# A change to a kernel

A Trainium2 kernel in raw Bass. Each change is traced through the code before it is run; then its result is given, and at the end why.

## The inputs

From the reference program:

~~~python
D_MODEL = 1024
BATCH = 1
SEQ = 256
DEPTH = 1
HEAD_DIM = 64
BLK = 128
NEG_INF = -1e30
SWA_WINDOW = 128
A_Q_HEADS = 4
A_KV_HEADS = 2
A_GROUP = A_Q_HEADS // A_KV_HEADS
A_COLS = (A_Q_HEADS + 2 * A_KV_HEADS) * HEAD_DIM
DILATED_PAIRS = ((128, 1), (512, 4), (2048, 16))
B_N_GROUPS = len(DILATED_PAIRS)
B_HEADS_PER_GROUP = 4
B_HEADS = B_N_GROUPS * B_HEADS_PER_GROUP
B_COLS = 3 * B_HEADS * HEAD_DIM
SEQ_ALIGN = BLK * max(d for _, d in DILATED_PAIRS)
C_HEADS = 8
C_NOPE = 64
C_ROPE = 32
C_V = 64
Q_LORA = 256
KV_LORA = 128
ROPE_THETA = 10000.0
C_COLS = Q_LORA + KV_LORA + C_ROPE
N_IN = A_COLS + B_COLS + C_COLS
D_MIX = A_Q_HEADS * HEAD_DIM + B_HEADS_PER_GROUP * HEAD_DIM + C_HEADS * C_V
N_BUCKETS = 32
MAX_DISTANCE = 2048
N_BIAS_HEADS = A_Q_HEADS + B_HEADS
N_GROUPS = 4
EXPERTS_PER_GROUP = 8
N_EXPERTS = N_GROUPS * EXPERTS_PER_GROUP
TOP_K = 2
D_EXPERT = 256
ROW_BLK = 256
DEEPNORM_ALPHA = (2 * DEPTH) ** 0.25
DEEPNORM_BETA = (8 * DEPTH) ** -0.25
def setup_inputs(seed=0):
    out = dict(first_inputs(seed))
    for name, value in second_inputs(seed + 1).items():
        if name != "x":
            out[name + "_2"] = value
    return out
def setup_inputs(seed=0):
    import zlib
    import numpy as np
    out = dict(_drawn_inputs(seed))
    spreads = {}
    factors = {'sinks': 7.357,
     'rel_bias': 2.99,
     'mla_q_norm': 4.641,
     'b_route_group': 4.45,
     'gqa_q_norm_2': 8.0,
     'gqa_k_norm_2': 8.0,
     'mem_norm_2': 8.0,
     'diff_lambda_2': 2.882,
     'diff_subln_2': 8.0,
     'b_route_expert': 2.982}
    for name, (base, spread) in spreads.items():
        noise = np.random.default_rng([zlib.crc32(name.encode()), seed]).standard_normal(out[name].shape)
        drawn = base * np.exp(spread * noise) if base else spread * noise
        out[name] = __import__('jax').numpy.asarray(drawn.astype(out[name].dtype))
    for name, factor in factors.items():
        out[name] = (out[name] * factor).astype(out[name].dtype)
    return out
~~~

## The kernel

This version passes the check below. Parts that the changes do not touch are left out, as marked.

~~~python
import math
from contextlib import ExitStack
import numpy as np
import concourse.bass as bass
from concourse import mybir
F32 = mybir.dt.float32
BF16 = mybir.dt.bfloat16
F32R = mybir.dt.float32r
I32 = mybir.dt.int32
ALU = mybir.AluOpType
ACT = mybir.ActivationFunctionType
X = mybir.AxisListType.X
P = 128
T = 256
D = 1024
KC = D // P
COLS = 256
SLOT = KC * COLS
RING = 12
# ... lines 20 to 22 left out
A_HEADS, B_HEADS, B_GROUPS, C_HEADS = 4, 4, 3, 8
# ... lines 24 to 27 left out
A_COLS, B_COLS = 512, 2304
# ... lines 29 to 32 left out
EXPERTS = GROUPS * PER_GROUP
# ... lines 34 to 36 left out
AT_ONCE = 4
PLACES = P // AT_ONCE
BUNCHES = EXPERTS // AT_ONCE
ROUNDS = T // PLACES
ABSENT = -1024.0
LAYERS = 2
# ... lines 43 to 50 left out
CONST = {}
# ... lines 52 to 56 left out
def constants():
# ... lines 58 to 92 left out
    for g, dil in enumerate(DILATIONS):
        at = A_HEADS + g * B_HEADS
# ... lines 95 to 97 left out
ITEMS = (["c_q", "c_kv", "a_q", "a_kv"]
         + [f"b_{x}{g}" for g in range(B_GROUPS) for x in "qkv"]
         + [f"w_out{s}" for s in range(4)])
FIRST_EXPERT = len(ITEMS)
# ... lines 102 to 120 stand in the diff
MIXERS_RING = 5
MEM_AT = 3
PIECES = {f"bunch{b}_{k}": 2 for b in range(BUNCHES) for k in range(GATE_UP)}
def slot_of(n):
    if n < FIRST_EXPERT:
        return n % MIXERS_RING
    return EXPERT_SLOTS[n - FIRST_EXPERT] if n < FIRST2 else (n - FIRST2) % MIXERS_RING
def bunch_item(b, j):
    return FIRST_EXPERT + PER_BUNCH * b + j
def all_loaded(n):
    return 16 * sum(PIECES.get(ITEMS[m], 1) for m in range(n + 1) if slot_of(m) == slot_of(n))
TAKEN_BY_DVE = ("bias", "xt2", "y1", "logit", "logitT", "rank", "swap")
Y_ORDER = ((0, 0), (0, 1), (1, 0), (1, 1), (2, 0), (3, 0), (2, 1), (3, 1))
def schedule():
    turns = []
    jobs = [("xt", k) for k in range(4)] + [("bias",), ("cnat", 0), ("cnat", 1), ("vec",)]
    jobs += [("tile1", n) for n in range(4)]
    jobs += [("ct",), ("tile1", 4), ("ckt",), ("avn",), ("cq", 0, 0), ("cq", 0, 1), ("cq", 1, 0), ("cq", 1, 1)]
    jobs += [("tile1", 5)] + [("ck", k) for k in range(4)] + [("cv", 0), ("cv", 1)]
    jobs += [("tile1", 10)] + [("cqt", k) for k in range(4)] + [("tile1", 11)]
# ... lines 141 to 143 left out
        fill += [("tile1", 4 + 2 * g), ("tile1", 5 + 2 * g), ("tile1", 10 + 2 * g), ("tile1", 11 + 2 * g),
                 ("bv", g, 0), ("bv", g, 1)]
    steps = [("A", 0, h) for h in range(A_HEADS)] + [("C", 0, h) for h in range(C_HEADS)]
    for n, s in enumerate(steps):
        turns.append((fill[n:n + 1], s))
    for h in range(B_HEADS):
        turns.append((fill[12 + h:13 + h], ("B", 0, h)))
    turns += [([], None), ([], None)]
    jobs = [("y1", s, tt) for s, tt in Y_ORDER]
    jobs += [("x1t", k) for k in range(4)] + [("logit",), ("logitT",), ("rank",)]
# ... lines 154 to 161 stand in the diff
                jobs.append(("swap", l, n - 1))
        turns.append((jobs, None))
        steps = ([("D", l, h) for h in range(D_HEADS)] + [("G", l, h) for h in range(G_HEADS)]
                 + [("M", l, h) for h in range(M_HEADS)])
        tiles = [[6, 7], [8, 15], [16, 12], [13], [14], [17, 9], [18], [20], [19], [10], [22], [21], [23], [11], [], []]
        before, behind = ([[] for _ in range(len(steps) + 2)] for _ in range(2))
        before[0].append(("swap", l, 5))
        for n, own in enumerate(tiles):
            for t in own:
                if 12 <= t <= 15:
                    behind[n + 1].append(("hsq", l, t))
                    before[n + 2].append(("swap", l, t))
                if t in V_TILES:
# ... lines 175 to 180 stand in the diff
        turns.append(([("y2", l, s, tt) for s, tt in Y_ORDER], None))
    return turns
TURNS = schedule()
JOBS = [job for jobs, _ in TURNS for job in jobs]
JOB = {job: n for n, job in enumerate(JOBS)}
# ... lines 186 to 188 left out
STEPS = [s for _, s in TURNS if isinstance(s, tuple)]
STEP = {s: n for n, s in enumerate(STEPS)}
S_JOBS = {"A": 1, "B": 3, "C": 1, "D": 2, "G": 1, "M": 1}
T_JOBS = {"A": 1, "B": 3, "C": 1, "D": 1, "G": 1, "M": 1}
# ... lines 193 to 197 left out
    return STEPS[step] in (("A", 0, 0), ("D", 0, 0), ("D", 1, 0))
def outputs_together():
    groups = []
    for n, (kind, l, h) in enumerate(STEPS):
        if kind != "B" and h % 2:
            groups[-1].append(n)
        else:
            groups.append([n])
    return groups
OUTS = outputs_together()
OUT_OF = {n: g for g, steps in enumerate(OUTS) for n in steps}
LAST_OUT_1 = OUT_OF[STEP[("B", 0, B_HEADS - 1)]] + 1
# ... lines 210 to 215 stand in the diff
    if kind == "cnat":
        return ["c_q", "c_kv"]
    if kind == "tile1":
        n = job[1]
        return ["a_q"] if n < 2 else ["a_kv"] if n < 4 else [f"b_q{(n - 4) // 2}"] if n < 10 else [f"b_k{(n - 10) // 2}"]
    if kind == "bv":
# ... lines 222 to 226 left out
    if kind == "tile2":
# ... lines 228 to 236 left out
A_Q_TILES = (("tile1", 0), ("tile1", 1))
OF_TILES, OF_ITEMS = ("tile1", "tile2"), ("bv", "y1", "y2")
# ... lines 239 to 251 left out
    before = [UNIT_OWNER[u - UNITS] for u, owner in enumerate(UNIT_OWNER) if owner == split and u >= UNITS]
# ... lines 253 to 256 left out
OPENING = [SPLIT[("tile1", 0)]] + [SPLIT[("tile2", l, 0)] for l in range(LAYERS)]
# ... lines 258 to 280 left out
def build(nc, ins, out):
    ctx = ExitStack()
    with ctx:
# ... lines 284 to 295 left out
        xT = sb("xT", [P, KC * T])
        mixT = sb("mixT", [P, KC * T])
        const = sb("const", [P, N_CONST])
        x_nat = sb("x_nat", [P, 2 * D])
        tiles = sb("tiles", [P, TILES2 * T])
        v_nat = sb("v_nat", [P, 2048])
        q_c = sb("q_c", [P, C_HEADS * T])
        k_c = sb("k_c", [P, C_HEADS * T])
# ... lines 304 to 317 left out
        def bank(n):
            return psum[:, n, :]
# ... lines 320 to 322 left out
        ident, swap, headsum, before = c_("ident"), c_("swap"), c_("headsum"), c_("before")
        slots = ring[:, :].rearrange("p (s k n) -> p s k n", s=RING, k=KC)
        x2 = x_nat[:, :].rearrange("p (t d) -> p t d", t=2)
# ... lines 326 to 362 left out
        mem_nat = tiles[:, 2048:4096].rearrange("p (t d) -> p t d", t=2)
        mem4 = tiles[:, 2048:4096].rearrange("p (t k q) -> p t k q", t=2, k=KC)
        memT = [bias[:, 2048 * l:2048 * l + 2048].rearrange("p (k t) -> p k t", k=KC) for l in range(LAYERS)]
        mem_k = v_c[:, :].rearrange("p (l n t) -> p l n t", l=LAYERS, n=2)
        mem_v = v_nat[:, 1024:2048].rearrange("p (l t n) -> p l t n", l=LAYERS, t=2)
        places4 = tiles[:, 0:256].rearrange("p (t e s) -> p t e s", t=2, e=AT_ONCE)
        places2 = tiles[:, 0:256].rearrange("p (t s) -> p t s", t=2)
        weighed4 = tiles[:, 256:512].rearrange("p (t e s) -> p t e s", t=2, e=AT_ONCE)
        weighed2 = tiles[:, 256:512].rearrange("p (t s) -> p t s", t=2)
        backs = [tiles[:, 512:768], tiles[:, 1536:1792]]
        gate_e = tiles[:, 768:1024]
        hidden = tiles[:, 1024:1280]
        hiddenT = tiles[:, 1280:1536].rearrange("p (k s) -> p k s", k=2)
        y_e = v_nat[:, 0:1024]
# ... lines 377 to 383 stand in the diff
        xn2 = probs[:, 0:2048].rearrange("p (t d) -> p t d", t=2)
        x4 = x_nat[:, :].rearrange("p (t k q) -> p t k q", t=2, k=KC)
        used = [0]
# ... lines 387 to 437 left out
        loaded = [sem(f"loaded{s}") for s in range(EXPERT_RING)]
# ... lines 439 to 441 left out
        table_in, bias_out, bias_in, mem_in = sem("table_in"), sem("bias_out"), sem("bias_in"), sem("mem_in")
        bias_b_in = sem("bias_b_in")
        p_ready = sem("p_ready")
        p_act, p_dve = sem("p_act"), sem("p_dve")
# ... lines 446 to 449 left out
        normed, turned, turned_out = sem("normed"), sem("turned"), sem("turned_out")
# ... lines 451 to 453 left out
        ln_var, ln_rstd, ln_done = sem("ln_var"), sem("ln_rstd"), sem("ln_done")
        route_dif, route_exp, route_m, route_x = sem("route_dif"), sem("route_exp"), sem("route_m"), sem("route_x")
        chosen_done, routed = sem("chosen_done"), sem("routed")
        placed, gathered_ready, gathered_out = sem("placed"), sem("gathered_ready"), sem("gathered_out")
        back_ready, back_out = sem("back_ready"), sem("back_out")
        gu_half = sem("gu_half")
        gu_ready, gate_exped, hidden_done = sem("gu_ready"), sem("gate_exped"), sem("hidden_done")
# ... lines 461 to 479 left out
            order = [j[2] for j in JOBS if j[0] == "tile2" and j[1] == l and j[2] in GATE_TILES]
# ... lines 481 to 486 left out
        def _(sp):
            def source(name):
# ... lines 489 to 499 left out
                if name[:2] == "b_":
                    at = A_COLS + 768 * "qkv".index(name[2]) + 256 * int(name[3])
# ... lines 502 to 505 left out
                if name[:4] == "mem_":
                    at = 256 * "kv".index(name[4])
# ... lines 508 to 513 left out
            def load(n):
                name, s = ITEMS[n], slot_of(n)
                src = source(name)
                sp.dma_start(slots[:, s, :, 0:src.shape[2]], src).then_inc(loaded[s], 16)
            def used_up(n):
                if n in LAST_SPLIT:
                    sp.wait_ge(lows, LAST_SPLIT[n] + 1)
                else:
                    sp.wait_ge(p_ready, LAST_JOB[ITEMS[n]] + 1)
# ... lines 523 to 529 left out
            def free_for_experts(n):
                k = slot_of(n)
                earlier = [m for m in range(FIRST_EXPERT, n) if slot_of(m) == k]
                if earlier:
                    sp.wait_ge(*expert_done(earlier[-1]))
                elif k < MIXERS_RING:
                    used_up(max(m for m in range(FIRST_EXPERT) if slot_of(m) == k))
                elif k < RING - 1:
                    owners = {UNIT_OWNER[u] for u in range(units_before(OPENING[1])) if u % UNITS // 2 == (k - 5) % 3}
                    sp.wait_ge(p_ready, max(max(users(n)) for n in owners) + 1)
                elif k == K_C:
                    sp.wait_ge(scores, s_first(STEP[("C", 0, C_HEADS - 1)]) + 1)
                elif k == TILES_MID:
                    sp.wait_ge(scores, s_first(STEP[("B", 0, B_HEADS - 1)]) + 3)
                elif k in (BIAS_LOW, BIAS_HIGH):
# ... lines 545 to 550 stand in the diff
                    sp.wait_ge(p_ready, JOB[("y1", 3, 1)] + 1)
            def load_expert(n):
                free_for_experts(n)
                b, j = divmod(n - FIRST_EXPERT, PER_BUNCH)
                e = b * AT_ONCE + j % AT_ONCE
                to = expert_slot(n)
                if j < GATE_UP:
                    half = j // AT_ONCE
                    for m, name in enumerate(("w_expert_gate", "w_expert_up")):
                        w = ins[name][0, e].rearrange("(p k) n -> p k n", p=P)
                        sp.dma_start(to[:, SLOT // 2 * m:SLOT // 2 * m + SLOT // 2].rearrange("p (k n) -> p k n", n=DE),
                                     w[:, 4 * half:4 * half + 4, :]).then_inc(loaded[slot_of(n)], 16)
                else:
                    sp.dma_start(to, ins["w_expert_down"][0, e].rearrange("(p k) n -> p (k n)", p=P)
                                 ).then_inc(loaded[slot_of(n)], 16)
            sp.dma_start(ident, ins["const_table"][:, 0:P]).then_inc(const_in, 16)
            sp.dma_start(x2, ins["x"][0].rearrange("(t p) d -> p t d", p=P)).then_inc(x_in, 16)
            for n in range(FIRST_EXPERT):
# ... lines 569 to 571 left out
                if n == 2:
                    sp.dma_start(const[:, P:N_CONST], ins["const_table"][:, P:N_CONST]).then_inc(const_rest_in, 16)
                    sp.wait_ge(p_dve, taken(JOB[("bias",)]))
                    sp.dma_start(bias_dram, bias_sb).then_inc(bias_out, 16)
                if n == 3:
                    sp.dma_start(w_uq, ins["w_uq"][0].rearrange("(k p) n -> p k n", p=P)).then_inc(latent_in, 16)
                    sp.dma_start(w_ukv, ins["w_ukv"][0]).then_inc(latent_in, 16)
                if n == 4:
                    sp.wait_ge(bias_out, 16)
                    sp.dma_start(bias3[:, 0:A_HEADS, :], shifted_rows(0, A_HEADS)).then_inc(bias_in, 16)
            for n in range(FIRST_EXPERT, FIRST2):
                load_expert(n)
            sp.wait_ge(routed, 1)
            some = sp.value_load(flags[0:1, 112:113], min_val=0, max_val=1)
            with sp.If(some):
                with sp.Fori(0, ROUNDS - 1) as r:
                    with sp.Fori(0, BUNCHES) as g:
                        flag = sp.value_load(flags[0:1, bass.ds(r * BUNCHES + g, 1)], min_val=0, max_val=1)
                        with sp.If(flag):
                            n = sp.value_load(flags[0:1, bass.ds(r * BUNCHES + g + 56, 1)], min_val=0, max_val=55)
                            sp.wait_ge(y_ready, n * 2 + 2 * BUNCHES)
                            for e in range(AT_ONCE):
                                if e:
                                    sp.wait_ge(more_used, n * 6 + e)
# ... lines 596 to 598 left out
                            for e in range(AT_ONCE):
                                if e:
                                    sp.wait_ge(more_used, n * 6 + 3 + e)
                                sp.dma_start(more_d, ins["w_expert_down"][0, bass.ds(g * AT_ONCE + e, 1)].rearrange(
                                    "o (p k) n -> p (o k n)", p=P)).then_inc(more_down_in, 16)
            for n in range(FIRST2, len(ITEMS)):
                if n < FIRST2 + MIXERS_RING:
                    sp.wait_ge(*last_expert_use(slot_of(n)))
# ... lines 607 to 610 left out
            for tt in range(2):
                sp.wait_ge(x_done, 2 * LAYERS - 1 + tt)
                sp.dma_start(out2[:, tt, :], x2[:, tt, :]).then_inc(stored, 16)
            sp.wait_ge(stored, 32)
        @block.gpsimd
        def _(pool):
            def small_loads():
                def vec(at, n, src):
                    pool.dma_start(vec_rows[at:at + n, 0:src.shape[1]], src).then_inc(vec_in, 16)
# ... lines 620 to 623 left out
                for at, name in ((35, "diff_subln_2"), (37, "gqa_q_norm_2"), (39, "gqa_k_norm_2")):
                    for j in range(2):
                        pool.dma_start(vec_rows[at:at + 2, HD * j:HD * j + HD], ins[name]).then_inc(vec_in, 16)
                pool.dma_start(sink, ins["sinks"][0].partition_broadcast(P)).then_inc(small_in, 16)
                pool.dma_start(route_b[0:GROUPS, :], ins["b_route_group"].rearrange("o g -> g o")).then_inc(small_in, 16)
                pool.dma_start(route_b[GROUPS:GROUPS + EXPERTS, :],
                               ins["b_route_expert"].rearrange("o g e -> (g e) o")).then_inc(small_in, 16)
# ... lines 631 to 633 left out
            pool.dma_start(router[:, :, 0:GROUPS],
                           ins["w_route_group"][0].rearrange("(k p) n -> p k n", p=P)).then_inc(router_in, 16)
            for g in range(GROUPS):
                pool.dma_start(router[:, :, GROUPS + PER_GROUP * g:GROUPS + PER_GROUP * (g + 1)],
                               ins["w_route_expert"][0, g].rearrange("(k p) n -> p k n", p=P)).then_inc(router_in, 16)
            pool.wait_ge(bias_out, 16)
            pool.wait_ge(p_ready, JOB[("cv", 1)] + 1)
            pool.dma_start(bias3[:, A_HEADS:BIAS_HEADS, :], shifted_rows(A_HEADS, BIAS_HEADS - A_HEADS)
# ... lines 642 to 652 stand in the diff
                               ).then_inc(post_in, 16)
        @block.tensor
        def _(pe):
            def arrived(name):
                pe.wait_ge(loaded[slot_of(ITEM[name])], all_loaded(ITEM[name]))
            def product(dst, left, right, first, last):
# ... lines 659 to 680 left out
            def output_product(dst, job, phase):
                order = [k for a, b in MIX_PARTS[phase] for k in range(a, b)]
                waits = {a: mix_part(phase, n) for n, (a, b) in enumerate(MIX_PARTS[phase])}
                return natural_product(dst, job, mix_low3, order, waits if job[-2:] == (0, 0) else {})
            def from_act(job):
                pe.wait_ge(p_act, taken(JOB[job]))
# ... lines 687 to 699 left out
            def run(job, j):
# ... lines 701 to 727 left out
                elif kind == "tile1":
                    mm = turned_product(dst, job, 0)
                elif kind == "avn":
                    from_act(("tile1", 3))
# ... lines 732 to 776 left out
                elif kind == "mk":
                    l, n = job[1:]
                    pe.wait_ge(memT_out, KC // 2)
# ... lines 780 to 786 left out
                elif kind == "x1t":
                    pe.wait_ge(ln_done, 2)
# ... lines 789 to 815 left out
                elif kind == "tile2":
# ... lines 817 to 819 left out
                    from_act(("tile2", l, n))
# ... lines 821 to 824 left out
                    from_act(("tile2", l, n))
# ... lines 826 to 849 left out
                        from_act(("tile1", tile))
# ... lines 851 to 867 left out
                        from_act(("tile1", 10 + 2 * g + 1))
# ... lines 869 to 900 left out
                        from_act(("tile2", l, 20 + h // 2))
# ... lines 902 to 914 left out
            def run_turn(step):
# ... lines 916 to 918 left out
                for m in range(T_JOBS[kind]):
# ... lines 920 to 923 left out
                    if kind in "AC":
                        at = [0, P, 2 * P]
                    elif kind == "B":
                        at = [P * m, 3 * P + T * m, 3 * P + T * m + P]
                    else:
                        at = [0, T, P, T + P]
                    for c, a in enumerate(at):
                        mm = pe.transpose(dst[:, P * c:P * c + P], pr[:, a:a + P], ident)
                    mm.then_inc(turned, 1)
            def run_out(group):
                steps = OUTS[group]
                kind, l, h = STEPS[steps[0]]
                apart = kind == "B" and h > 0
                if group > apart:
                    pe.wait_ge(o_out, group - apart)
                if kind == "B":
                    from_act(("bv", B_GROUPS - 1, 1))
                elif kind == "A":
                    from_act(("avn",))
                elif kind == "C":
                    from_act(("cv", 1))
                elif kind == "D":
# ... lines 946 to 951 stand in the diff
                    if kind == "B":
                        return [vb[:, tt, m, HD * h:HD * h + HD] for tt in range(2)]
                    if kind == "C":
                        return [vc3[:, tt, HD * h:HD * h + HD] for tt in range(2)]
                    if kind == "D":
                        return [v2[:, tt, h // 2, HD * (h % 2):HD * (h % 2) + HD] for tt in range(2)]
                    if kind == "G":
                        return [v2[:, tt, 3, HD * (h // 3):HD * (h // 3) + HD] for tt in range(2)]
                    return [mem_v[:, l, tt, HD * h:HD * h + HD] for tt in range(2)]
                for m in range(T_JOBS[kind]):
                    last = m == T_JOBS[kind] - 1
                    pe.wait_ge(turned_out, t_first(steps[-1]) + m + 1)
                    for tt in range(2):
                        for step in steps:
                            h = STEPS[step][2]
                            n = t_first(step) + m
                            o = bank(5)[HD * (h % 2):HD * (h % 2) + HD, 0:T]
                            pt = probsT[:, 512 * (n % 4):512 * (n % 4) + 512]
                            v = values(h, m)[tt]
                            if tt == 0:
                                mm = pe.matmul(o, v, pt[:, 0:T], start=(m == 0), stop=False)
                            elif kind in "ABC":
                                mm = pe.matmul(o[:, P:T], v, pt[:, T:T + P], start=False, stop=last)
# ... lines 975 to 993 stand in the diff
                                      hidden.rearrange("p (q k) -> p k q", k=2)[:, k, :], ident)
                mm.then_inc(hT_ready, 1)
            def add_back(back):
                for tt in range(2):
                    for half in range(2):
                        mm = pe.matmul(bank(2 * tt + half), back[:, P * tt:P * tt + P],
# ... lines 1000 to 1020 stand in the diff
                    pe.wait_ge(loaded[slot_of(n)], all_loaded(n))
                for half in range(2):
                    for k in range(2):
                        for e, n in enumerate(items):
                            a = D * k + 512 * half
                            mm = pe.matmul(bank((7, 5)[half])[PLACES * e:PLACES * e + PLACES, :],
# ... lines 1027 to 1032 left out
            def more_bunch(n):
# ... lines 1034 to 1036 left out
                pe.wait_ge(gathered_out, 2 * i + 2)
                for e in range(AT_ONCE):
                    pe.wait_ge(more_in, n * (32 * AT_ONCE) + 32 * (e + 1))
# ... lines 1040 to 1046 left out
                mm.then_inc(gu_ready, 1)
# ... lines 1048 to 1051 left out
                for e in range(AT_ONCE):
                    pe.wait_ge(more_down_in, n * (16 * AT_ONCE) + 16 * (e + 1))
# ... lines 1054 to 1061 left out
                    if e < AT_ONCE - 1:
                        mm.then_inc(more_used, 1)
                pe.wait_ge(y0_out, i + 1)
                pe.wait_ge(y1_out, i + 1)
                add_back(backs[0])
            def experts():
# ... lines 1068 to 1076 stand in the diff
                                      x2[:, m // 2, 512 * (m % 2):512 * (m % 2) + 512],
                                      start=True, stop=False, skip_group_check=True)
                    if b + 1 < BUNCHES:
# ... lines 1080 to 1089 left out
                    pe.wait_ge(back_out, min(b + 2, BUNCHES))
                    pe.wait_ge(gathered_out, 2 * min(b + 2, BUNCHES))
# ... lines 1092 to 1097 left out
                pe.wait_ge(memT_out, KC // 2)
                with pe.If(some):
                    with pe.Fori(0, ROUNDS - 1) as r:
                        with pe.Fori(0, BUNCHES) as g:
                            flag = pe.value_load(flags[0:1, bass.ds(r * BUNCHES + g, 1)], min_val=0, max_val=1)
                            with pe.If(flag):
                                n = pe.value_load(flags[0:1, bass.ds(r * BUNCHES + g + 56, 1)], min_val=0, max_val=55)
                                more_bunch(n)
                for b in range(4):
                    mm = pe.matmul(bank(b), zeros_b[:, 0:P], zeros_b[:, :], start=False, stop=True, skip_group_check=True)
# ... lines 1108 to 1123 stand in the diff
                    if not opens(step):
                        run_turn(step - 1)
                elif jobs == []:
# ... lines 1127 to 1134 left out
        def _(act):
# ... lines 1136 to 1141 left out
            act.dma_start(bucket_sb[:, 0:VALS], ins["const_bucket"]).then_inc(table_in, 16)
            act.dma_start(rel_sb, ins["rel_bias"]).then_inc(table_in, 16)
            act.dma_start(unseen_sb, ins["const_unseen"]).then_inc(table_in, 16)
            def take(job, j):
# ... lines 1146 to 1156 left out
                elif kind == "tile1":
# ... lines 1158 to 1193 left out
                elif kind == "tile2":
                    l, n = job[1:]
                    if 12 <= n <= 15:
                        act.activation(sq_tile(n), src[:, 0:T], ACT.Square).then_inc(squared, 1)
                        at = (37 if n < 15 else 39) + l
# ... lines 1199 to 1218 left out
            def gate_sigmoid(l, n):
                e = exp_tile(n)
                act.wait_ge(p_act, taken(JOB[("tile2", l, n)]))
                link(act.activation(e, e, ACT.Ln, bias=1.0))
                act.activation(e, e, ACT.Exp, scale=-1.0).then_inc(sigmoid, 1)
            def exps(step):
# ... lines 1225 to 1229 left out
                if step >= 2:
                    act.wait_ge(turned, t_first(step - 1))
# ... lines 1232 to 1260 left out
            def outs(group):
                h = STEPS[OUTS[group][0]][2]
                act.wait_ge(o_out, group)
                act.wait_ge(o_ready, group + 1)
                act.activation(mix3[:, h // 2, :], bank(5)[:, 0:T], ACT.Copy
                               ).then_inc(o_out, 1)
            def take_turned(step):
                kind = STEPS[step][0]
                w = 3 * P if kind in "ABC" else 4 * P
                for m in range(T_JOBS[kind]):
# ... lines 1271 to 1274 left out
                    act.wait_ge(turned, n + 1)
# ... lines 1276 to 1280 left out
            def layer_stats(n, tt):
                act.wait_ge(ln_var, 2 * n + tt + 1)
                inverse_root(ln_rs[:, tt:tt + 1], mv3[:, tt, 1:2], bias=eps5).then_inc(ln_rstd, 1)
            def start_layer(l, tt):
                if l == 0:
                    act.wait_ge(ln_done, 2 + tt + 1)
# ... lines 1287 to 1292 left out
            def high(n):
                item = item_split(n)
                act.wait_ge(loaded[slot_of(item)], all_loaded(item))
# ... lines 1296 to 1298 left out
            def x_high(phase, part):
                if phase == 0:
                    act.wait_ge(p_act, taken(JOB[("xt", 3)]))
                else:
                    act.wait_ge(p_dve, taken(JOB[("xt2", phase - 1, part // 2, part % 2)]))
# ... lines 1304 to 1319 left out
            def memory_turned(k):
                act.wait_ge(mem_turned, k + 1)
                for l in range(LAYERS):
                    for c in range(2):
                        at = 16 + 8 * l + 2 * k + c
# ... lines 1325 to 1327 left out
            def gathered_part(i, half, to):
                act.wait_ge(gathered_ready, 2 * i + half + 1)
                act.activation(to[:, 4 * half:4 * half + 4, :], bank(4 + half).rearrange("p (k s) -> p k s", k=4), ACT.Copy
                               ).then_inc(gathered_out, 1)
            def gate_exp(i):
                act.wait_ge(gu_ready, i + 1)
# ... lines 1334 to 1347 left out
            def experts():
# ... lines 1349 to 1365 left out
                with act.If(some):
                    with act.Fori(0, ROUNDS - 1) as r:
                        with act.Fori(0, BUNCHES) as g:
                            flag = act.value_load(flags[0:1, bass.ds(r * BUNCHES + g, 1)], min_val=0, max_val=1)
                            with act.If(flag):
                                n = act.value_load(flags[0:1, bass.ds(r * BUNCHES + g + 56, 1)], min_val=0, max_val=55)
                                more_bunch(n + BUNCHES)
# ... lines 1373 to 1388 stand in the diff
                for job in jobs:
# ... lines 1390 to 1399 stand in the diff
                    if job == ("tile1", 0):
                        act.wait_ge(c_sums, 1)
                        inverse_root(c_rs, c_sq).then_inc(c_rstd, 1)
                    if not BY_DVE[j]:
# ... lines 1404 to 1407 left out
                        if job[0] == "y2" and job[2] == 3:
                            l, tt = job[1], job[3]
                            act.wait_ge(y_sum, 2 * l + tt + 1)
                            inverse_root(y_rs[:, tt:tt + 1], y_ms[:, tt:tt + 1], 1.0 / D, eps6).then_inc(y_rstd, 1)
                        if job == ("y2", 0, 2, 1):
                            start_layer(1, 0)
                        if job == ("tile2", 0, 3):
                            act.wait_ge(lam_sum, 1)
                            act.activation(lam_e, lam_s, ACT.Exp).then_inc(lam_exp, 1)
                    elif job[:2] == ("y1", 3):
                        layer_stats(0, job[2])
                    elif job[0] == "logitT":
                        act.wait_ge(route_dif, 1)
                        act.activation(g_exp, g_dif, ACT.Exp).then_inc(route_exp, 1)
                        act.wait_ge(route_m, 1)
# ... lines 1423 to 1429 stand in the diff
                    if not opens(step):
                        take_turned(step - 1)
# ... lines 1432 to 1434 left out
                    if what[0] in "DG" and STEP[what] - STEP[("D", what[1], 0)] in (4, 6, 8):
                        n = (STEP[what] - STEP[("D", what[1], 0)]) // 2 - 2
                        act.wait_ge(o_out, OUT_OF[STEP[("D", what[1], 2 * n)]] + 1)
# ... lines 1438 to 1451 left out
        def _(dve):
# ... lines 1453 to 1521 left out
            def take(job, j):
# ... lines 1523 to 1550 left out
                elif kind == "swap":
# ... lines 1552 to 1556 left out
                    else:
                        dve.wait_ge(p_act, taken(JOB[("tile2", l, n)]))
# ... lines 1559 to 1574 left out
            def maxes(step):
# ... lines 1576 to 1580 left out
                if kind in "AB" and step >= 2:
                    dve.wait_ge(turned, t_first(step - 1))
# ... lines 1583 to 1649 left out
            def outs(group):
                kind, l, h = STEPS[OUTS[group][0]]
                chunk = {"A": 0, "B": 2, "C": 4, "D": 0, "G": 3, "M": 6}[kind] + h // 2
                dve.wait_ge(o_ready, group + 1)
                rows = slice(HD * (h % 2), HD * (h % 2) + HD) if kind == "B" else ALL
                src = bank(5)[rows, 0:T]
                if kind in "GM":
                    n = GATE_TILES[chunk]
                    if (kind, h) == ("G", 0):
                        dve.wait_ge(o_out, group)
                    dve.wait_ge(gate_silu, silu_nth(l, n))
                    dve.tensor_tensor(mix3[rows, chunk, :], src, tile3[rows, n, :], ALU.mult).then_inc(o_out, 1)
                else:
                    dve.tensor_copy(mix3[rows, chunk, :], src).then_inc(o_out, 1)
# ... lines 1664 to 1675 left out
            def scaled(n, tt):
                dve.wait_ge(ln_rstd, 2 * n + tt + 1)
                xs = x2[:, tt, :]
                dve.scalar_tensor_tensor(xs, xs, ln_rs[:, tt:tt + 1], ln_row[:, 1, :], ALU.mult, ALU.add
                                         ).then_inc(ln_done, 1)
# ... lines 1681 to 1745 left out
            def places(g, r, then):
# ... lines 1747 to 1749 left out
                else:
                    rk, gt = (a[:, :, bass.ds(g * AT_ONCE, AT_ONCE)] for a in (rank3, gates3))
                    at = CONST["places"][0] + PLACES
# ... lines 1753 to 1774 left out
            def more_bunch(n, g, r):
                i = n + BUNCHES
                at = [0]
                def mlink(ins_):
                    at[0] += 1
                    ins_.then_inc(moe_chain, 1)
                    dve.wait_ge(moe_chain, n * LINKS + at[0])
# ... lines 1782 to 1786 left out
            def experts():
# ... lines 1788 to 1791 left out
                for b in range(BUNCHES):
# ... lines 1793 to 1798 left out
                    if b == MEM_AT - 1:
                        dve.wait_ge(mem_in, 16)
                        link(rms(mem_sq[:, 0:1], mem_nat[:, 0, :], D, mem_junk, 1e-6))
                        rms(mem_sq[:, 1:2], mem_nat[:, 1, :], D, mem_junk, 1e-6).then_inc(mem_sum, 1)
# ... lines 1803 to 1861 left out
            def end_layer(l, tt):
                dve.wait_ge(p_act, taken(JOB[("y2", l, 3, tt)]))
                dve.tensor_reduce(y_ms[:, tt:tt + 1], y_sq[:, 4 * tt:4 * tt + 4], X, ALU.add).then_inc(y_sum, 1)
                link(gained(l, 3, tt))
                dve.wait_ge(y_rstd, 2 * l + tt + 1)
                dve.scalar_tensor_tensor(x2[:, tt, :], y_nat[:, tt, :], y_rs[:, tt:tt + 1], x2[:, tt, :],
# ... lines 1868 to 1873 stand in the diff
                    if step == 0:
                        dve.wait_ge(bias_in, 16)
                    if what == ("B", 0, 0):
                        dve.wait_ge(bias_b_in, 16)
# ... lines 1878 to 1885 stand in the diff
                        silu(*due)
                    subs_due, gates_due, lows_now, lows_due = [], [], lows_due, []
                    if not jobs or jobs[0][0] != "swap":
# ... lines 1889 to 1896 left out
                for job in jobs:
# ... lines 1898 to 1907 left out
                    if job == ("tile1", 0):
                        latent_sums()
                    if job == ("tile1", 2):
# ... lines 1911 to 1927 left out
                    if job[0] == "tile2" and job[2] in GATE_TILES:
                        gates_due.append(job[1:])
                    if job == ("tile2", 0, 3):
# ... lines 1931 to 1943 left out
                        end_layer(job[1], job[3])
                    j += 1
# ... lines 1946 to 1951 stand in the diff
                    if drained == 0:
                        norms(step)
                        if OUT_OF[step - 1] != OUT_OF[step]:
                            outs(OUT_OF[step - 1])
                    else:
                        outs(OUT_OF[step])
                    if STEPS[step][0] == "M":
                        mix_low_part(STEPS[step][1] + 1, drained)
# ... lines 1960 to 1982 left out
~~~

## The check

Each version is built for the chip and then run in the instruction-level simulator with its race detector on. The run must end, and the outputs must be finite and agree with the reference within bounds. A version can fail by a data race, a semaphore race, a deadlock, NaN or inf, wrong values, a read of memory that it has not written, or a refusal by the build. The simulator fills memory that was never written with NaN and refuses most reads of bytes that still belong to an earlier tile.

## Change 1, to the kernel above

~~~diff
--- before.py
+++ after.py
@@ -102,19 +102,25 @@
 ITEMS += [f"bunch{b}_{k}" for b in range(BUNCHES) for k in range(3 * AT_ONCE)]
 LOAD_ORDER2 = [0, 1, 2, 3, 4, 7, 8, 6, 9, 10, 5, 11]
 for _l in range(LAYERS):
-    ITEMS += [f"mem_k{_l}", f"mem_v{_l}"] + [f"in{_l}_{n}" for n in LOAD_ORDER2] + [f"out{_l}_{s}" for s in range(4)]
+    _in = [f"in{_l}_{n}" for n in LOAD_ORDER2]
+    ITEMS += ([f"mem_k{_l}", f"mem_v{_l}"] + _in if _l == 0 else [f"mem_k{_l}"] + _in + [f"mem_v{_l}"])
+    ITEMS += [f"out{_l}_{s}" for s in range(4)]
 ITEM = {name: n for n, name in enumerate(ITEMS)}
-BIAS_LOW, BIAS_HIGH, PROBS_T, MIX_T, X_T, K_C, TILES_MID = range(RING, RING + 7)
-FIRST_SLOTS = (K_C, TILES_MID, BIAS_HIGH, BIAS_LOW, PROBS_T, 2, 3, 4, 0, 1, 6, 9, 7, 10, 5, 8, 11, MIX_T, X_T)
-ONCE = (TILES_MID, BIAS_HIGH, BIAS_LOW)
+BIAS_LOW, BIAS_HIGH, PROBS_T, MIX_T, X_T, K_C, TILES_MID, LN_ROWS = range(RING, RING + 8)
+FIRST_SLOTS = (K_C, TILES_MID, BIAS_HIGH, BIAS_LOW, PROBS_T, 2, 3, 4, 0, 1, 6, 9, 7, 10, 5, 8, 11, MIX_T, LN_ROWS, X_T)
+ONCE = (TILES_MID, BIAS_HIGH, BIAS_LOW, LN_ROWS)
+NEXT_LAYERS = (0, 1, 2, 3)
 EXPERT_RING = len(FIRST_SLOTS)
 PER_BUNCH = 12
 def expert_slots():
-    at = list(FIRST_SLOTS)
+    at, free = [], list(FIRST_SLOTS)
     for i in range(PER_BUNCH * BUNCHES):
-        if at[i] not in ONCE:
-            at.append(at[i])
-    return at[:PER_BUNCH * BUNCHES]
+        last = i >= PER_BUNCH * (BUNCHES - 1)
+        at.append(next(k for k in free if not (last and k in NEXT_LAYERS)))
+        free.remove(at[-1])
+        if at[-1] not in ONCE:
+            free.append(at[-1])
+    return at
 EXPERT_SLOTS = expert_slots()
 GATE_UP = 8
 FIRST2 = FIRST_EXPERT + PER_BUNCH * BUNCHES
@@ -154,8 +160,11 @@
     turns.append((jobs, None))
     turns.append(([], "experts"))
     for l in range(LAYERS):
-        jobs = [("mk", l, 0), ("mk", l, 1), ("xt2", l, 0, 0), ("xt2", l, 0, 1), ("mv", l, 0),
-                ("xt2", l, 1, 0), ("xt2", l, 1, 1), ("mv", l, 1)]
+        turned = [[("xt2", l, tt, half) for half in range(2)] for tt in range(2)]
+        if l == 0:
+            jobs = [("mk", l, 0), ("mk", l, 1), ("mv", l, 0)] + turned[0] + turned[1] + [("mv", l, 1)]
+        else:
+            jobs = turned[0] + [("mk", l, 0)] + turned[1] + [("mk", l, 1)]
         for n in range(6):
             jobs.append(("tile2", l, n))
             if n >= 1:
@@ -175,6 +184,9 @@
                     behind[n + 1].append(("vn", l, t))
         for n in range(3):
             behind[6 + 2 * n].append(("hso", l, n))
+        if l:
+            for tt in range(2):
+                behind[13 + tt].append(("mv", l, tt))
         for n, s in enumerate(steps):
             turns.append((before[n] + [("tile2", l, t) for t in tiles[n]] + behind[n], s))
         turns += [([], None), ([], None)]
@@ -210,6 +222,7 @@
 def due_out(step):
     last = step - 2
     return OUT_OF[last] if not opens(step) and not opens(step - 1) and OUTS[OUT_OF[last]][-1] == last else None
+LONG = ("tile1", "bv", "tile2", "mv")
 S_OWNER = [n for n, s in enumerate(STEPS) for _ in range(S_JOBS[s[0]])]
 def item_of(job):
     kind = job[0]
@@ -377,7 +390,8 @@
         gathered2 = [q_c[:, 1024 * m:1024 * m + 1024].rearrange("p (k s) -> p k s", k=KC) for m in range(2)]
         more_g, more_u, more_d = (ring[:, SLOT * k:SLOT * k + SLOT] for k in (9, 10, 11))
         beyond_ring = {BIAS_LOW: bias[:, 0:2048], BIAS_HIGH: bias[:, 2048:4096], PROBS_T: probsT[:, :],
-                       MIX_T: mixT[:, :], X_T: xT[:, :], K_C: k_c[:, :], TILES_MID: tiles[:, 2048:4096]}
+                       MIX_T: mixT[:, :], X_T: xT[:, :], K_C: k_c[:, :], TILES_MID: tiles[:, 2048:4096],
+                       LN_ROWS: tiles[:, 4096:6144]}
         def expert_slot(n):
             k = slot_of(n)
             return ring[:, SLOT * k:SLOT * k + SLOT] if k < RING else beyond_ring[k]
@@ -545,6 +559,8 @@
                     sp.wait_ge(maxed, STEP[("B", 0, B_HEADS - 1)] + 1)
                 elif k == PROBS_T:
                     sp.wait_ge(o_ready, LAST_OUT_1)
+                elif k == LN_ROWS:
+                    sp.wait_ge(ln_done, 2)
                 elif k == X_T:
                     sp.wait_ge(p_ready, JOB[("logit",)] + 1)
                 else:
@@ -642,11 +658,11 @@
                            ).then_inc(bias_b_in, 16)
             for n, name in enumerate(("ln1_g", "ln1_b")):
                 pool.dma_start(ln_row[:, n, :], ins[name][0].partition_broadcast(P)).then_inc(ln1_in, 16)
-            pool.wait_ge(ln_done, 2)
+            pool.wait_ge(gu_half, 1)
+            pool.dma_start(mem_nat, ins["mem_2"][0].rearrange("(t p) d -> p t d", p=P)).then_inc(mem_in, 16)
+            pool.wait_ge(gu_ready, 1 + FIRST_SLOTS.index(LN_ROWS) // PER_BUNCH)
             for n, name in enumerate(("ln2_g", "ln2_b")):
                 pool.dma_start(ln_row[:, n, :], ins[name][0].partition_broadcast(P)).then_inc(ln2_in, 16)
-            pool.wait_ge(gu_half, 1)
-            pool.dma_start(mem_nat, ins["mem_2"][0].rearrange("(t p) d -> p t d", p=P)).then_inc(mem_in, 16)
             pool.wait_ge(p_ready, JOB[("mv", 0, 1)] + 1)
             for n in range(LAYERS):
                 pool.dma_start(post_row[:, n, :], ins["post_norm_2"][n].partition_broadcast(P)
@@ -946,6 +962,8 @@
                     from_act(("vn", l, 6 + h // 2))
                 elif kind == "G":
                     from_act(("vn", l, 16))
+                else:
+                    from_act(("mv", l, 1))
                 def values(h, m):
                     if kind == "A":
                         return [va[:, tt, HD * (h // 2):HD * (h // 2) + HD] for tt in range(2)]
@@ -975,19 +993,23 @@
                             else:
                                 mm = pe.matmul(o, v, pt[:, T:2 * T], start=False, stop=last)
                 mm.then_inc(o_ready, 1)
-            def gather():
-                for half in range(2):
-                    dst = bank(4 + half)
-                    for c in range(4):
-                        k = 4 * half + c
-                        for tt in range(2):
-                            mm = pe.matmul(dst[:, P * c:P * c + P],
-                                           x2[:, tt, :].rearrange("p (q k) -> p k q", k=KC)[:, k, :],
-                                           places2[:, tt, :], start=(tt == 0), stop=(tt == 1))
-                    mm.then_inc(gathered_ready, 1)
+            def gather_half(half):
+                dst = bank(4 + half)
+                for c in range(4):
+                    k = 4 * half + c
+                    for tt in range(2):
+                        mm = pe.matmul(dst[:, P * c:P * c + P],
+                                       x2[:, tt, :].rearrange("p (q k) -> p k q", k=KC)[:, k, :],
+                                       places2[:, tt, :], start=(tt == 0), stop=(tt == 1))
+                mm.then_inc(gathered_ready, 1)
+            def turn_weighed():
                 for tt in range(2):
                     mm = pe.transpose(bank(7)[:, P * tt:P * tt + P], weighed2[:, tt, :], ident)
                 mm.then_inc(back_ready, 1)
+            def gather():
+                for half in range(2):
+                    gather_half(half)
+                turn_weighed()
             def turn_hidden(dst):
                 for k in range(2):
                     mm = pe.transpose(dst[:, P * k:P * k + P],
@@ -1000,21 +1022,18 @@
                                        y_e[:, 512 * half:512 * half + 512], start=False, stop=False,
                                        skip_group_check=True)
                 mm.then_inc(summed, 1)
-            def gate_up(b):
-                for half in range(2):
-                    pe.wait_ge(gathered_out, 2 * b + half + 1)
-                    items = [bunch_item(b, AT_ONCE * half + e) for e in range(AT_ONCE)]
-                    for n in items:
-                        pe.wait_ge(loaded[slot_of(n)], all_loaded(n))
-                    for k in range(4 * half, 4 * half + 4):
-                        for e, n in enumerate(items):
-                            w = expert_slot(n).rearrange("p (m k n) -> p m k n", m=2, k=4)[:, :, k % 4, :]
-                            mm = pe.matmul(bank(6)[PLACES * e:PLACES * e + PLACES, :],
-                                           gathered2[b % 2][:, k, PLACES * e:PLACES * e + PLACES], w,
-                                           start=(k == 0), stop=(k == KC - 1))
-                    if half == 0:
-                        mm.then_inc(gu_half, 1)
-                mm.then_inc(gu_ready, 1)
+            def gate_up(b, half):
+                pe.wait_ge(gathered_out, 2 * b + half + 1)
+                items = [bunch_item(b, AT_ONCE * half + e) for e in range(AT_ONCE)]
+                for n in items:
+                    pe.wait_ge(loaded[slot_of(n)], all_loaded(n))
+                for k in range(4 * half, 4 * half + 4):
+                    for e, n in enumerate(items):
+                        w = expert_slot(n).rearrange("p (m k n) -> p m k n", m=2, k=4)[:, :, k % 4, :]
+                        mm = pe.matmul(bank(6)[PLACES * e:PLACES * e + PLACES, :],
+                                       gathered2[b % 2][:, k, PLACES * e:PLACES * e + PLACES], w,
+                                       start=(k == 0), stop=(k == KC - 1))
+                mm.then_inc((gu_half, gu_ready)[half], 1)
             def down(b):
                 items = [bunch_item(b, GATE_UP + e) for e in range(AT_ONCE)]
                 for n in items:
@@ -1068,9 +1087,13 @@
                 pe.wait_ge(p_dve, taken(JOB[("rank",)]))
                 pe.wait_ge(setup, 2)
                 pe.wait_ge(placed, 1)
-                gather()
+                gather_half(0)
                 for b in range(BUNCHES):
-                    gate_up(b)
+                    gate_up(b, 0)
+                    if b == 0:
+                        gather_half(1)
+                        turn_weighed()
+                    gate_up(b, 1)
                     if b == 0:
                         for m in range(4):
                             pe.matmul(bank(m), diagonal[:, P * (m // 2):P * (m // 2) + P],
@@ -1108,16 +1131,22 @@
                     if b % 2 == 1:
                         mm.then_inc(moe_done, 1)
             j = step = drained = 0
+            out_due = None
             for jobs, what in TURNS:
                 if what in STEP:
                     step = STEP[what]
                     run_scores(step)
-                    if due_out(step) is not None:
-                        run_out(due_out(step))
+                    out_due = due_out(step)
                     drained = 0
                 for job in jobs:
                     run(job, j)
                     j += 1
+                    if out_due is not None and job[0] in LONG:
+                        run_out(out_due)
+                        out_due = None
+                if out_due is not None:
+                    run_out(out_due)
+                    out_due = None
                 if what == "experts":
                     experts()
                 elif what is not None:
@@ -1373,16 +1402,15 @@
                 act.wait_ge(y_ready, 2 * BUNCHES)
                 for n in AT_EXPERTS:
                     high(n)
-                for tt in range(2):
-                    layer_stats(1, tt)
+                layer_stats(1, 0)
             j = step = drained = 0
             gates_due = []
+            out_due = None
             for jobs, what in TURNS:
                 if what in STEP:
                     step = STEP[what]
-                    if due_out(step) is not None and STEPS[step - 2][0] == "D":
-                        outs(due_out(step))
                     exps(step)
+                    out_due = due_out(step) if STEPS[step - 2][0] == "D" else None
                     if what == ("B", 0, 2):
                         mix_high(0, 0)
                     drained = 0
@@ -1390,10 +1418,12 @@
                     for n in SPLIT_AT.get(j, ()):
                         high(n)
                     if job == ("mk", 0, 1):
+                        layer_stats(1, 1)
+                    if job == ("mv", 0, 0):
                         start_layer(0, 0)
                     if job == ("xt2", 0, 0, 0):
                         start_layer(0, 1)
-                    if job == ("mk", 1, 1):
+                    if job == ("mk", 1, 0):
                         start_layer(1, 1)
                     if job[0] == "xt2":
                         x_high(job[1] + 1, 2 * job[2] + job[3])
@@ -1423,7 +1453,13 @@
                         act.activation(e_x, e_t, ACT.Exp).then_inc(route_x, 1)
                     if job[0] == "tile2" and job[2] in GATE_TILES:
                         gates_due.append(job[1:])
+                    if out_due is not None and job[0] in LONG:
+                        outs(out_due)
+                        out_due = None
                     j += 1
+                if out_due is not None:
+                    outs(out_due)
+                    out_due = None
                 if what == "experts":
                     experts()
                 elif what is not None:
@@ -1868,6 +1904,7 @@
                                          ALU.mult, ALU.add).then_inc(x_done, 1)
             j = step = drained = 0
             subs_due, gates_due, lows_due, lows_now = [], [], [], []
+            out_due = None
             for jobs, what in TURNS:
                 if what in STEP:
                     step = STEP[what]
@@ -1878,8 +1915,7 @@
                     if not opens(step):
                         norms(step - 1)
                     maxes(step)
-                    if due_out(step) is not None and STEPS[step - 2][0] != "D":
-                        outs(due_out(step))
+                    out_due = due_out(step) if STEPS[step - 2][0] != "D" else None
                     for due in subs_due:
                         sub_norm(*due)
                     for due in gates_due:
@@ -1946,6 +1982,12 @@
                     for n in lows_now:
                         low(n)
                     lows_now = []
+                    if out_due is not None and job[0] in LONG:
+                        outs(out_due)
+                        out_due = None
+                if out_due is not None:
+                    outs(out_due)
+                    out_due = None
                 if what == "experts":
                     experts()
                 elif what is None and jobs == []:
~~~

### Trace

1. Hunks in order.
 - `ITEMS`: layer 1's `mem_v1` moves behind its `in` items. `LN_ROWS` (id 19) joins `FIRST_SLOTS` and `ONCE`. `expert_slots` becomes a free list that keeps slots 0 to 3 out of the last bunch.
 - `schedule`: layer 0 opens mk, mk, mv0, four xt2, mv1. Layer 1 opens xt2, xt2, mk, xt2, xt2, mk, with `mv` at turns 13 and 14.
 - `LONG`; `beyond_ring[LN_ROWS] = tiles[:, 4096:6144]`; SP waits `ln_done` 2 for it.
 - Pool: `mem_nat` loads first, then the ln2 rows after `gu_ready`.
 - PE: `from_act(("mv", l, 1))` for M outputs; `gather` and `gate_up` split into halves (banks 4, 5, 6, 7); `run_out` deferred until after the first long job.
 - ACT: `layer_stats(1, 1)`, `start_layer` and `outs` move.
 - DVE: `outs` moves after the first long job.

2. Expert slots. `FIRST_SLOTS` has 20 entries; LN_ROWS is at index 18 and X_T at 19. Reused slots are appended behind the untouched ones, so items 0 to 19 take the list in order. After four ONCE slots drop out, 16 rotate. For items 84 to 95 the choice skips 0 to 3, leaving exactly 12 slots, so `next` always finds one and the 12 are distinct. Their earlier owners lie at or below item 83, in bunch 6 or before; bunch 7 waits on nothing that waits on itself. `loaded` has 20 semaphores, so index 19 exists.

3. Are the LN_ROWS bytes free? SP waits `ln_done` 2 before writing them, the same condition that formerly let Pool overwrite `ln_row`. Item 18 is bunch 1, j = 6, a gate/up item of half 1. Pool's threshold is 1 + 18 // 12 = 2, and `gu_ready` 2 comes from the last matmul of `gate_up(1, 1)`, itself after the full `loaded` count. The Trainium skill's tensor page has matmuls completing in program order, so every read is over and ln2 may land. The definition of `ln_row` is left out; the view's name and size (two rows of 1024) fit.

4. Does Pool's reorder starve anything? `mem_nat` needs `gu_half` 1. TILES_MID is item 1, in half 0 of bunch 0, which that increment covers. DVE asks for `mem_in` at b = 2. The ln2 load then follows bunch 1 and needs nothing of the memory path. No cycle appears.

5. Split gather. PE: `gather_half(0)` gives `gathered_ready` 1; ACT's `gathered_part(0, 0)` gives `gathered_out` 1; `gate_up(0, 0)` waits 1. Then `gather_half(1)` gives 2, and `gate_up(0, 1)` waits 2. Bank 6's open sums are untouched by banks 4, 5 and 7, so no `start` in another bank clears their bits. Later bunches call half 0 then half 1 as before. `gu_half` and `gu_ready` keep their counts, one per bunch.

6. Ring after the experts. Relative to FIRST2: mem_k0 0, mem_v0 1, in0 2 to 13, out0 14 to 17, mem_k1 18, in1 19 to 30, mem_v1 31, out1 32 to 35. Item 31 uses slot 1, whose predecessor 26 holds tiles 12 and 13, finished by turn 3. out1_2 (34) follows 29, tiles 10 and 11, last used in turn 13; out1_3 follows 30, tile 23, turn 12. mv(1, 1) runs at turn 14, ahead of y2. Item 23 (in1_4) waits for mk(1, 1), which precedes every tile2 job of layer 1. No loop here.

7. Late mv(1). It reads `memT[1]`, bias columns 2048 to 4096. Could a layer buffer overwrite it? It already had to live through all of layer 0 up to layer 1's opening, and the same layer code runs in both, while `post_row` was always loaded before layer 1's mv. `mem_v` has its own l slice. A write made only in layer 1 would have to sit in an omitted line.

8. First reader of mem_v1. M steps are indices 12 to 15, and their first group (12, 13) falls due at turn 15. mv(1, 1) is taken in turn 14, and `from_act(("mv", l, 1))` orders PE behind it. For layer 0 the job is in the opening. `mv` is absent from `TAKEN_BY_DVE`, which agrees with waiting on `p_act`, though the full `BY_DVE` rule is omitted.

9. Deferred output. PE: scores, jobs through the first long one, `run_out`, remaining jobs, turn. ACT and DVE use the same JOB order and the same LONG test, with a fallback after the loop. Does ACT's `exps(step)` before `outs` lock? It needs scores and maxes of this step and `turned` of an earlier turn; PE emits the scores first and DVE runs `maxes` ahead of its jobs, so neither needs the deferred output. Besides `turned_out` and the values' `p_act`, PE's `run_out(group)` needs `o_out` of an earlier group only, produced in an earlier turn. ACT's `take_turned`, which reuses probsT, stays behind `run_out` in all orders.

10. Consumers of outputs. D group 0 falls due at turn 3, and ACT's read at index 4 waits `OUT_OF + 1`; groups 1 and 2 fall due at 5 and 7, read at 6 and 8. For G, the silu calls now precede `outs`, and `outs` still waits `gate_silu`. `outs` of G 0 waits `o_out` of the last D group, done by ACT in an earlier or the same turn without needing DVE's later work.

11. Moved statistics. DVE's `scaled(1, 1)` waits `ln_rstd` 4, now raised at ACT's ("mk", 0, 1), after taking ("mk", 0, 0). Could PE's mk(0, 0) wait for DVE work that follows `scaled(1, 1)`? The printed wait is `memT_out`; the bank wait is omitted. mk(0, 0) was already the first job, so its bank cannot have depended on start_layer's norm. `start_layer(0, 0)` at mv(0, 0) waits `ln_done` 3, and `start_layer(0, 1)` waits 4 at the first xt2; the `ln_rstd` rises that DVE's `scaled` needs for both precede them in ACT's order.

12. The third job was xt2, which sat behind the norm; it is now mv(0, 0), which does not. If its bank is one DVE is still draining from the experts' sums, the generic bank wait must cover it. That line is omitted, as is the job-to-bank map. Printed lines show no fault there.

13. Layer 1's opening: xt2(1, 0, *) need `start_layer(1, 0)`, issued at y2(0, 2, 1); `start_layer(1, 1)` comes at mk(1, 0), ahead of the takes of xt2(1, 1, *). ACT's `x_high` for tt 0 waits only `p_dve` of xt2(1, 0, *), which does not need tt 1.

14. Weighing. No printed line gives a failure. The riskiest new access is the expert weights over the ln rows, closed by `ln_done` 2 in front and `gu_ready` 2 behind. The residual doubt is mv(0, 0)'s bank, where a conflict or a stall would come first. The forecast is a pass.

Verdict before the run: it passes the check (chance of passing: 75 in 100).

### Result

The version passed the check. It also gave the right result on a Trainium2 chip.

## Why change 1 passed

A near version failed with a data race:

~~~text
RaceCondition: Single-core race (core 0)
WRITE(v_nat) without proper synchronization with prior op READ(v_nat) which is PE instruction #3386, but this WRITE is only synchronized with PE instructions through #3383.
Prior Instruction I-5042 :  PE Matmult out=[dt.float32@psum_set+2560:[[4096, 64], [1, 256]]] in=[dt.float32@probsT_set+256:[[2048, 128], [1, 256]], dt.float32@v_nat_set+1792:[[2048, 128], [1, 64]]] start_tensor_calc=False stop_tensor_calc=True tile_size=(128, 64) tile_position=(0, 0) 
[cut]
~~~

From that version to this one:

~~~diff
--- before.py
+++ after.py
@@ -187,5 +187,5 @@
         if l:
             for tt in range(2):
-                behind[14 + tt].append(("mv", l, tt))
+                behind[13 + tt].append(("mv", l, tt))
         for n, s in enumerate(steps):
             turns.append((before[n] + [("tile2", l, t) for t in tiles[n]] + behind[n], s))
@@ -963,4 +963,6 @@
                 elif kind == "G":
                     from_act(("vn", l, 16))
+                else:
+                    from_act(("mv", l, 1))
                 def values(h, m):
                     if kind == "A":
~~~

The easiest place to break is `mem_v` for layer 1. The take of `("mv", 1, 1)` now fills it late, and the M outputs read it soon after.

The M steps are indices 12 to 15 of a layer. The group of steps 12 and 13 falls due at turn 15, where PE's `run_out` reads `mem_v[:, l, tt, ...]`. Here `behind[13 + tt]` puts the second `mv` in turn 14, and `from_act(("mv", l, 1))` makes PE wait until its copy has been taken.

The near version had `behind[14 + tt]` and no `else`. `tiles[15]` is empty, so `mv(1, 1)` was turn 15's first LONG job and `run_out` followed its matmuls at once. The message's read at `v_nat_set+1792` is 1024 + 512 + 256: layer 1, `tt` 1, head 0, written to bank 5 (offset 2560). The unordered write is likely the copy of `mv(1, 1)`; its own wait reaches only #3383, likely that job's last matmul.

The rule comes from the message and the architecture skill page: engines are ordered only by semaphores. A wait on the product orders the copy behind the product, not the later reader behind the copy. Before the change, `mv` stood in the layer's opening, many jobs ahead. Either hunk without the other is not run.

The trace in hindsight. Step 8 decided it: it placed the first M group at turn 15, `mv(1, 1)` in turn 14, and named the wait that orders PE behind the copy. The slot count (16 rotating, less 4, gives 12), the LN_ROWS threshold 2 and the ring items 26, 29 and 30 recount correctly.

Step 14 called the expert weights over the ln rows the riskiest access; the near run shows `mem_v` was a tighter one. Steps 7, 11 and 12 rested partly on left-out lines: later users of the bias bytes and `post_row`, and the bank waits. The pass settles the doubt over `mv(0, 0)`'s bank for this schedule in the simulator; the chip's right result is separate evidence.

To carry over. When a producing job is moved close to its reader in a hand-synchronized kernel, check that the reading engine waits for the copy out of PSUM, since its own earlier matmuls do not order that copy.
